# A change to a kernel

A Trainium2 kernel in Tile for eight cores. Each change is traced through the code before it is run; then its result is given, and at the end why.

## The inputs

From the reference program:

~~~python
D_MODEL = 1024
BATCH = 1
SEQ = 512
DEPTH = 1
MIX_WIDTH = 256
CONV_K = 3
GMLP_GROUPS = 4
GMLP_CHUNK = 128
HEAD_DIM = 64
SB_HEADS = MIX_WIDTH // HEAD_DIM
FOX_HEADS = MIX_WIDTH // HEAD_DIM
Q_BLOCK = 128
N_BRANCH = 4
FFN_HIDDEN = -(-8 * D_MODEL // (3 * 256)) * 256
EPS = 1e-6
IN_SPLIT_SIZES = (MIX_WIDTH, MIX_WIDTH, MIX_WIDTH, 2 * MIX_WIDTH, MIX_WIDTH, MIX_WIDTH, MIX_WIDTH,
                  MIX_WIDTH, MIX_WIDTH, MIX_WIDTH, FOX_HEADS, N_BRANCH * D_MODEL)
N_IN = sum(IN_SPLIT_SIZES)
kernel_name = 'hybrid_gated_conv_gmlp_stickbreak_fox'
_drawn_inputs = setup_float32
def setup_float32(seed: int = 0) -> dict:
    key = jax.random.key(0)
    ks = jax.random.split(key, 16)
    f32 = jnp.float32
    nrm = lambda k, shape: jax.random.normal(k, shape, f32)
    return {
        'x': nrm(ks[0], (BATCH, SEQ, D_MODEL)),
        'norm_mix_g': 1.0 + 0.05 * nrm(ks[1], (DEPTH, D_MODEL)),
        'w_in': nrm(ks[2], (DEPTH, D_MODEL, N_IN)) * D_MODEL ** -0.5,
        'w_conv': nrm(ks[3], (DEPTH, CONV_K, MIX_WIDTH)) * CONV_K ** -0.5,
        'w_spatial': nrm(ks[4], (DEPTH, GMLP_GROUPS, GMLP_CHUNK, GMLP_CHUNK)) * GMLP_CHUNK ** -0.5,
        'b_spatial': 1.0 + 0.1 * nrm(ks[5], (DEPTH, GMLP_GROUPS, GMLP_CHUNK)),
        'gmlp_ln_g': 1.0 + 0.05 * nrm(ks[6], (DEPTH, MIX_WIDTH)),
        'gmlp_ln_b': 0.02 * nrm(ks[7], (DEPTH, MIX_WIDTH)),
        'fox_q_norm_g': 1.0 + 0.05 * nrm(ks[8], (DEPTH, HEAD_DIM)),
        'fox_k_norm_g': 1.0 + 0.05 * nrm(ks[9], (DEPTH, HEAD_DIM)),
        'fox_forget_b': 2.0 + 0.5 * nrm(ks[10], (DEPTH, FOX_HEADS)),
        'w_branch': nrm(ks[11], (DEPTH, N_BRANCH, MIX_WIDTH, D_MODEL)) * MIX_WIDTH ** -0.5,
        'w_out': nrm(ks[12], (DEPTH, D_MODEL, D_MODEL)) * D_MODEL ** -0.5,
        'norm_ffn_g': 1.0 + 0.05 * nrm(ks[13], (DEPTH, D_MODEL)),
        'w_ffn_in': nrm(ks[14], (DEPTH, D_MODEL, 2 * FFN_HIDDEN)) * D_MODEL ** -0.5,
        'w_ffn_out': nrm(ks[15], (DEPTH, FFN_HIDDEN, D_MODEL)) * FFN_HIDDEN ** -0.5,
    }
def setup_float32(seed=0):
    import zlib
    import numpy as np
    out = dict(_drawn_inputs(seed))
    spreads = {}
    factors = {'gmlp_ln_g': 5.007,
     'gmlp_ln_b': 8.0,
     'fox_q_norm_g': 8.0,
     'fox_k_norm_g': 7.116,
     'b_spatial': 2.746,
     'norm_ffn_g': 2.722}
    for name, (base, spread) in spreads.items():
        noise = np.random.default_rng([zlib.crc32(name.encode()), seed]).standard_normal(out[name].shape)
        drawn = base * np.exp(spread * noise) if base else spread * noise
        out[name] = __import__('jax').numpy.asarray(drawn.astype(out[name].dtype))
    for name, factor in factors.items():
        out[name] = (out[name] * factor).astype(out[name].dtype)
    return out
def setup_inputs():
    return {k: jnp.asarray(v).astype(jnp.bfloat16) for k, v in setup_float32(0).items()}
~~~

## The kernel

This version passes the check below. Parts that the changes do not touch are left out, as marked.

~~~python
import ml_dtypes
import numpy as np
import concourse.bass as bass
from concourse import mybir
ALL = ("core_a", "core_b", "hbm")
PAIR = ("core_a", "core_b")
BF = mybir.dt.bfloat16
F32 = mybir.dt.float32
ACT = mybir.ActivationFunctionType
OP = mybir.AluOpType
AX = mybir.AxisListType
ET = mybir.EngineType
P = 128
NIN = 6916
HID = 2816
EPS = 1e-6
NEG = -1e30
def input_shard_spec():
    return {
# ... lines 20 to 26 left out
        "w_out": (None, None, ALL),
        "norm_ffn_g": (None, ALL),
        "w_ffn_out": (None, None, ALL),
# ... lines 30 to 48 left out
def kernel(tc, ins, outs):
# ... lines 50 to 52 left out
    pid_s = nc.sync.partition_id()
    pid_a = nc.scalar.partition_id()
    pid_v = nc.vector.partition_id()
    V_, S_, G_, T_ = nc.vector, nc.scalar, nc.gpsimd, nc.tensor
# ... lines 57 to 59 left out
    ):
        def st(shape, dt, name):
            return sb.tile(shape, dt, name=name)
        def pt(shape, dt, name, bank):
            return ps.tile(shape, dt, name=name, tag=f"bank{bank}", bufs=1)
        def mm(o, l, r, start=False, stop=False):
            T_.matmul(out=o, lhsT=l, rhs=r, start=start, stop=stop, skip_group_check=True)
        r_st = st([P, 8, 8], F32, "r_st")
        r_cv = st([P, 2, 512], BF, "r_cv")
        r_gm = st([P, 2, 512], BF, "r_gm")
        r_sb = st([64, 8, 256], BF, "r_sb")
        r_fx = st([64, 8, 256], BF, "r_fx")
        r_mg = [st([P, 8, 256], BF, f"r_mg{i}") for i in range(2)]
        r_h = [st([P, 8, 256], BF, f"r_h{i}") for i in range(2)]
        r_ss = [st([P, 8, 2], F32, f"r_ss{i}") for i in range(2)]
        HT = ((0, 128), (128, 128), (256, 96))
        r_hid = [[st([m, 8, 256], BF, f"r_hid{i}_{t}") for t, (_, m) in enumerate(HT)] for i in range(2)]
        r_o = [st([P, 8, P], BF, f"r_o{i}") for i in range(4)]
        shared = [r_st, r_cv, r_gm, r_sb, r_fx, *r_mg, *r_h, *r_ss, *r_hid[0], *r_hid[1], *r_o]
        with (
            tc.collective(replica_groups=[list(range(8))], shared_outs=[t[:] for t in shared], sems=len(shared)) as cc,
            tc.manual_schedule(engines={ET.PE, ET.Activation, ET.DVE, ET.Pool, ET.SP}),
        ):
            sems = {id(t): s for t, s in zip(shared, cc.sems)}
            def send(dst, src, pattern="R p f -> S p R f", **kw):
                inc = cc.remote_dma_broadcast_einops(dst[:], src, remote_sem=sems[id(dst)], repeat=pattern, **kw)
                cc.wait_inc(sems[id(dst)], inc, acquire=[dst[:]])
            dma = nc.sync.dma_start
            x = ins["x"][0]
            w_in = ins["w_in"][0].rearrange("(k p) n -> p k n", p=P)
            xt = [st([P, 1024], BF, f"x{c}") for c in range(4)]
            Wqk = st([P, 8, 128], BF, "Wqk")
            Wt = st([P, 8, 256], BF, "Wt")
            Wu = st([P, 8, 66], BF, "Wu")
            Wc = st([P, 8, 96], BF, "Wc")
            Wg = st([P, 8, 4, P], BF, "Wg")
            h64 = (pid_s // 2) * 64
            r32 = pid_s * 32
            def ldx(c):
                dma(out=xt[c][:], in_=x[c * P:(c + 1) * P, :])
            def ldw(t, c0, off, n):
                dma(out=t[:, :, c0:c0 + n], in_=w_in[:, :, bass.ds(off, n)])
            def ldg(n):
                dma(out=Wg[:, :, n, :], in_=w_in[:, :, bass.ds(pid_s * P + (2820 + 1024 * n), P)])
            def ld(shape, name, src):
                t = st(shape, BF, name)
                dma(out=t[:], in_=src)
                return t
            nmg = st([8, P], BF, "nmg")
            hold = {BF: st([1, 2], BF, "holdb"), F32: st([1, 2], F32, "holdf")}
            def after(t):
                dma(out=hold[t.dtype][:], in_=t[0:1, 0:2])
            ldx(0)
            ldx(1)
            dma(out=nmg[:], in_=ins["norm_mix_g"][0].rearrange("(k p) -> k p", p=P))
            ldx(2)
            ldx(3)
            ldw(Wqk, 0, h64 + 1280, 64)
            ldw(Wqk, 64, h64 + 1536, 64)
            ldw(Wu, 64, pid_s // 2 + 2816, 1)
            ldw(Wu, 0, r32 + 768, 32)
            ldw(Wu, 32, r32 + 1024, 32)
            mask = st([P, 1536], BF, "mask")
            mrow = mask_d[bass.ds(pid_s % 2, 1), :, :].rearrange("o p f -> p (o f)")
            dma(out=mask[:, 0:768], in_=mrow[:, 0:768])
            for i in range(4):
                ldw(Wt, 64 * i, h64 + (1792 + 256 * i), 64)
            bfg = ld([P, 1], "bfg", ins["fox_forget_b"][:, :].partition_broadcast(P))
            qg = ld([64, 1], "qg", ins["fox_q_norm_g"][:, :].rearrange("o t -> t o"))
            kg = ld([64, 1], "kg", ins["fox_k_norm_g"][:, :].rearrange("o t -> t o"))
            dma(out=mask[:, 768:1536], in_=mrow[:, 768:1536])
            for i in range(3):
                ldw(Wc, 32 * i, r32 + 256 * i, 32)
            ldg(0)
            wsp = ld([P, P], "wsp", ins["w_spatial"][0, 0])
            lng = ld([P, 32], "lng", ins["gmlp_ln_g"][:, :].partition_broadcast(P))
            lnb = ld([P, 32], "lnb", ins["gmlp_ln_b"][:, :].partition_broadcast(P))
            ldg(1)
            bsp = ld([P, 1], "bsp", ins["b_spatial"][0].rearrange("o t -> t o"))
            wconv = ld([32, 3], "wconv", ins["w_conv"][0].rearrange("k c -> c k"))
            gff = ld([P, 1], "gff", ins["norm_ffn_g"][:, :].rearrange("o t -> t o"))
            ident = st([P, P], BF, "ident")
            ones = st([P, P], BF, "ones")
            nones = st([P, P], BF, "nones")
# ... lines 144 to 157 stand in the diff
            qfT = st([66, 256], BF, "qfT")
            G_.memset(qfT[64:66, :], 1.0)
            xc = st([32, 514], F32, "xc")
            G_.memset(xc[:, 0:2], 0.0)
            kgf = st([66, 1], F32, "kgf")
            G_.memset(kgf[64:66, :], 1.0)
            wps = pt([P, 512], F32, "wps", 0)
            def warm(n):
# ... lines 166 to 177 stand in the diff
            V2 = st([P, 4, 2, 64], BF, "V2")
# ... lines 179 to 194 stand in the diff
                    T_.transpose(out=tps[c][:, k, :], in_=xs[c][:, k * P:(k + 1) * P], identity=ident[:])
            def evac(c, nd):
                sl = slice(c * P, (c + 1) * P)
                V_.tensor_tensor(out=xnT[:, 0:nd, sl], in0=tps[c][:, 0:nd, :], in1=gmx[:, 0:nd].unsqueeze(2).to_broadcast([P, nd, P]), op=OP.mult)
                for k in range(nd, 8):
                    S_.activation(out=xnT[:, k, sl], in_=tps[c][:, k, :], func=ACT.Copy, scale=gmx[:, k:k + 1])
            qk = pt([P, 512], F32, "qk", 3)
            uvf = pt([P, 4, 65], F32, "uvf", 6)
            tk = [None, None]
            def g1(c):
                sl = slice(c * P, (c + 1) * P)
                for k in range(8):
                    mm(qk[:, sl], Wqk[:, k, :], xnT[:, k, sl], k == 0, k == 7)
            def gu(c):
                for k in range(8):
                    mm(uvf[:, c, :], xnT[:, k, c * P:(c + 1) * P], Wu[:, k, 0:65], k == 0, k == 7)
            def g2(c):
                if c % 2 == 0:
                    tk[c // 2] = pt([P, 2, 256], F32, f"tk{c // 2}", 1 + c // 2)
                o = tk[c // 2][:, c % 2, :]
                for k in range(8):
                    mm(o, xnT[:, k, c * P:(c + 1) * P], Wt[:, k, :], k == 0, k == 7)
            xscale(0)
# ... lines 218 to 243 stand in the diff
            S_.mul(out=qT[:, 0:128], in_=qk[0:64, bass.ds(s_a, P)], mul=0.125)
            S_.mul(out=qT[:, 128:256], in_=qk[0:64, bass.ds(384 - s_a, P)], mul=0.125)
            uv = st([P, 4, 64], F32, "uv")
            usq = st([P, 4, 64], F32, "usq")
            S_.copy(out=uv[:], in_=uvf[:, :, 0:64])
            S_.activation(out=usq[:], in_=uvf[:, :, 0:64], func=ACT.Square)
            V_.scalar_tensor_tensor(out=usq[:], in0=usq[:], scalar=1.0 / 0.044715, in1=uv[:], op0=OP.add, op1=OP.mult)
            Z = [pt([P, 512], F32, "z0", 4), pt([P, 256], F32, "z1", 5)]
            zv = [Z[0][:, 0:256], Z[0][:, 256:512], Z[1][:, 0:128], Z[1][:, 128:256]]
            mm(Z[0][:], ident[:], mask[:, 0:512], True)
            mm(Z[1][:], ident[:], mask[:, 512:768], True)
            g2(0)
            for kb in range(4):
                mm(zv[kb], kT[:, kb * P:(kb + 1) * P], qT[:, :] if kb < 2 else qT[:, 128:256], False, True)
            spb = st([P, 768], BF, "spb")
            S_.activation(out=spb[:, 0:512], in_=Z[0][:], func=ACT.Softplus)
            S_.activation(out=spb[:, 512:768], in_=Z[1][:], func=ACT.Softplus)
            spf = st([P, 4], F32, "spf")
            S_.activation(out=spf[:].unsqueeze(2), in_=uvf[:, :, 64:65], func=ACT.Softplus, bias=nbf[:], scale=-1.0)
            sph = st([P, 2, 4], BF, "sph")
            V_.tensor_copy(out=sph[:, 0, :], in_=spf[:])
            V_.tensor_tensor(out=sph[:, 1, :], in0=spf[:], in1=sph[:, 0, :], op=OP.subtract)
# ... lines 266 to 280 stand in the diff
                                     in1=rsf[:, 4 * i + 2 * c:4 * i + 2 * c + 2].unsqueeze(2).to_broadcast([P, 2, 64]), op=OP.mult)
            def vcopy(i):
                S_.copy(out=V2[:, 2 * i:2 * i + 2, :, :], in_=tk[i][:].rearrange("p c (a d) -> p c a d", d=64)[:, :, 0:4:3, :])
            fnorm(0)
            sv = [spb[:, 0:256], spb[:, 256:512], spb[:, 512:640], spb[:, 640:768]]
            for kb in range(4):
                mm(zv[kb], negtri[:], sv[kb], False, True)
            mm(zv[0], nones[:], sv[1], False, True)
            for o, i in ((0, 2), (0, 3), (1, 2), (1, 3)):
                mm(zv[o][:, 128:256], nones[:], sv[i], False, True)
            mm(zv[2], nones[:], sv[3], False, True)
            Cp = pt([P, 4], F32, "Cp", 3)
            for hl in range(2):
                mm(Cp[:], tri[:], sph[:, hl, :], hl == 0)
            for c in range(3):
                for hl in range(2):
                    mm(Cp[:, c + 1:4], ones[:], sph[:, hl, c:c + 1].to_broadcast([P, 3 - c]), False, c == 2 and hl == 1)
            g2(2)
            Cf = st([P, 4], F32, "Cf")
            V_.tensor_copy(out=Cf[:], in_=Cp[:])
            V_.tensor_copy(out=qkn[:, :, 128:129], in_=Cf[:].unsqueeze(2))
            V_.tensor_tensor(out=qkn[:, :, 129:130], in0=Cf[:].unsqueeze(2), in1=qkn[:, :, 128:129], op=OP.subtract)
            ge2 = st([P, 4, 64], F32, "ge2")
            gl = st([P, 4, 64], F32, "gl")
            vst = st([P, 2, 4], F32, "vst")
            vsq = st([P, 4, 32], F32, "vsq")
            wsb = st([P, 768], BF, "wsb")
            S_.activation(out=ge2[:], in_=usq[:], func=ACT.Tanh, scale=0.7978845608028654 * 0.044715)
# ... lines 309 to 314 stand in the diff
            V_.tensor_reduce(out=vst[:, 1, :], in_=vsq[:], axis=AX.X, op=OP.add)
            vstf = vst[:].rearrange("p a c -> p (a c)")
            send(r_st, vstf)
            ldg(2)
            after(vstf)
            ldg(3)
            wbr = ins["w_branch"][0]
            wb01 = st([P, 2, 2, P], BF, "wb01")
# ... lines 323 to 330 stand in the diff
                qkp[i] = pt([66, 2, 256], BF, f"qkp{i}", 6 if i == 0 else 1)
                for c in range(2):
                    T_.transpose(out=qkp[i][0:64, 0, c * P:(c + 1) * P], in_=qkn[:, 2 * i + c, 0:64], identity=ident[:])
                for c in range(2):
# ... lines 335 to 355 stand in the diff
                S_.activation(out=pr[a][:], in_=L[a][:], func=ACT.Exp, bias=mx[:, a:a + 1], accum_out=sm[:, a:a + 1])
# ... lines 357 to 386 stand in the diff
            var = st([P, 4], F32, "var")
            rsv = st([P, 4], F32, "rsv")
# ... lines 389 to 473 stand in the diff
                sl = slice(256 * i, 256 * i + 256)
                if n < 2:
                    rb = (r_cv, r_gm)[n]
                    for j in range(2):
                        mm(bp[:], wb01[:, n, j, :], rb[:, j, sl], j == 0, j == 1)
                else:
                    rb = (r_sb, r_fx)[n - 2]
                    for b in range(2):
                        s = b if i == 0 else 1 - b
                        for h in range(4):
                            mm(bp[:, b * P:(b + 1) * P], wb23[:, n - 2, h, :], rb[:, 2 * h + s, i * P:(i + 1) * P], h == 0, h == 3)
                br[i][n] = bp
            mg = [st([P, 256], BF, f"mg{i}") for i in range(2)]
            gfh = st([P, 1], F32, "gfh")
            G_.tensor_scalar(out=gfh[:], in0=gff[:], scalar1=0.5, scalar2=None, op0=OP.mult)
            G_.tensor_tensor(out=ident2[:], in0=ident[:], in1=ident[:], op=OP.add)
            ORD = (2, 1, 3, 0)
            def combine(i):
                sl = slice(256 * i, 256 * i + 256)
                pn = [sb.tile([P, 256], BF, name=f"pn{n}", bufs=2) for n in range(4)]
                for n in ORD:
                    V_.scalar_tensor_tensor(out=pn[n][:], in0=gt[n][:, sl], scalar=1.0, in1=br[i][n][:], op0=OP.add, op1=OP.mult)
# ... lines 496 to 521 stand in the diff
            hps = [None, None]
            hsq = [None, None]
            def wres(i):
                hps[i] = pt([P, 256], F32, "hp", 6 + i)
                for c in range(2):
                    mm(hps[i][:, c * P:(c + 1) * P], xsl[:, 2 * i + c, :], ident2[:], c == 0)
            def wout(i):
                hp = hps[i]
                for k in range(8):
                    mm(hp[:], wo[:, k, :], r_mg[i][:, k, :], False, k == 7)
                hg = sb.tile([P, 256], BF, name="hg", bufs=2)
                hs = sb.tile([P, 256], BF, name="hs", bufs=2)
                V_.tensor_scalar(out=hg[:], in0=hp[:], scalar1=gfh[:], scalar2=None, op0=OP.mult)
                S_.activation(out=hs[:], in_=hp[:], func=ACT.Square, scale=0.5)
                S_.mul(out=hb[:, 256 * i:256 * i + 256], in_=hp[:], mul=0.5)
                hsq[i] = hs
                send(r_h[i], hg[:])
            def wss(i):
                ssp = pt([P, 2], F32, "ssp", 5)
                for c in range(2):
                    mm(ssp[:, c:c + 1], hsq[i][:, c * P:(c + 1) * P], ones[:, 0:1], True, True)
                sse = sb.tile([P, 2], F32, name="sse", bufs=2)
                V_.tensor_copy(out=sse[:], in_=ssp[:])
                send(r_ss[i], sse[:])
            def rnorm(i):
                ssh = sb.tile([P, 2], F32, name="ssh", bufs=2)
# ... lines 548 to 555 stand in the diff
            def rbcast(i, rhl):
                Rp = pt([P, 256], F32, "Rp", 5)
# ... lines 558 to 565 stand in the diff
                fp = pt([P, 256], F32, "fp", 1 + nfp[0] % 4)
                nfp[0] += 1
                for k in range(8):
                    mm(fp[0:m, :], wfi[:, k, g, m0:m0 + m], r_h[i][:, k, :], k == 0, k == 7)
                return fp
            def ffn_g(i, t, fp):
                m = HT[t][1]
                ga = sb.tile([P, 256], F32, name="ga", bufs=2)
                th = sb.tile([P, 256], F32, name="th", bufs=2)
                ga2 = sb.tile([P, 256], F32, name="ga2", bufs=2)
                sg = sb.tile([P, 256], F32, name="sg", bufs=2)
                V_.tensor_tensor(out=ga[0:m], in0=fp[0:m, :], in1=R[i][0:m], op=OP.mult)
                S_.activation(out=th[0:m], in_=ga[0:m], func=ACT.Tanh, scale=0.5)
                G_.tensor_tensor(out=ga2[0:m], in0=ga[0:m], in1=Rh[i][0:m], op=OP.mult)
                V_.scalar_tensor_tensor(out=sg[0:m], in0=th[0:m], scalar=1.0, in1=ga2[0:m], op0=OP.add, op1=OP.mult)
                return sg
            def ffn_u(i, t, fp, sg):
                m = HT[t][1]
                hid = sb.tile([m, 256], BF, name=f"hid{i}{t}")
                V_.tensor_tensor(out=hid[:], in0=fp[0:m, :], in1=sg[0:m], op=OP.mult)
                send(r_hid[i][t], hid[:])
            wres(0)
            wres(1)
# ... lines 589 to 616 stand in the diff
                ffn_u(1, t, ffn_mm(1, t, 1), sg)
            ov = out[0].rearrange("(c p) (r d) -> c p r d", p=P, d=P)
            op_ = [pt([P, P], F32, f"op{c}", (6, 7, 5, 1)[c]) for c in range(4)]
            def ffo(c, t):
                if t == 0:
                    mm(op_[c][:], hb[:, c * P:(c + 1) * P], ident[:], True)
                for r in range(8):
                    mm(op_[c][:], r_hid[c // 2][t][:, r, (c % 2) * P:(c % 2 + 1) * P], wfo[t][:, r, :], False, t == 2 and r == 7)
            def fin(c):
                fo = sb.tile([P, P], BF, name="fo", bufs=4)
                S_.copy(out=fo[:], in_=op_[c][:])
                send(r_o[c], fo[:])
                dma(out=ov[c], in_=r_o[c][:])
            for c in range(2):
                for t in range(3):
                    ffo(c, t)
                fin(c)
            for t in range(2):
                ffo(2, t)
                ffo(3, t)
            for c in (2, 3):
                ffo(c, 2)
                fin(c)
~~~

## The check

Each version is built for the chip and then run in the instruction-level simulator with its race detector on. The run must end, and the outputs must be finite and agree with the reference within bounds. A version can fail by a data race, a semaphore race, a deadlock, NaN or inf, wrong values, a read of memory that it has not written, or a refusal by the build. The simulator fills memory that was never written with NaN and refuses most reads of bytes that still belong to an earlier tile. Tile gives a tile its slot at its first write; tiles of one tag take their slots in the order in which the code first writes them, while other ready work may be reordered; a deadlock over slots is found when the kernel is built. The race detector takes semaphore waits and drains, with what follows from them, as order. Queue order serves between TensorE's matmuls and transposes, except in the row-tile case below; on another engine it does not order a compute instruction's write after an earlier compute instruction's read, whatever the distance. It also counts as data races, when nothing orders them, two engines on one PSUM bank and 32-partition quadrant, reads included; two matmuls from different row tiles of one tiling mode into one bank and quadrant; and two Pool instructions in which different Q7 cores both read or both write the same 16 partitions, the cores being counted from each operand's start partition. A wait on an engine's compute instruction covers its earlier compute instructions. Most reads of SBUF or PSUM bytes last written under another tensor's name are refused, padding included.

## Change 1, to the kernel above

~~~diff
--- before.py
+++ after.py
@@ -144,14 +144,12 @@
             negtri = st([P, P], BF, "negtri")
             tri = st([P, P], BF, "tri")
             ident2 = st([P, P], BF, "ident2")
-            nhalf = st([P, 8], F32, "nhalf")
             wrm = st([P, 512], BF, "wrm")
             def sel(o, i, op, base, cm, step):
                 G_.affine_select(out=o, in_=i, compare_op=op, fill=0.0, base=base, pattern=[[step, P]], channel_multiplier=cm)
             G_.memset(ones[:], 1.0)
             V_.memset(wrm[:], 0.0)
             sel(ident[:], ones[:], OP.is_equal, 0, 1, -1)
-            G_.memset(nhalf[:], -0.5)
             G_.memset(nones[:], -1.0)
             sel(negtri[:], nones[:], OP.is_ge, 0, 1, -1)
             sel(tri[:], ones[:], OP.is_ge, 0, -1, 1)
@@ -166,12 +164,17 @@
                 for _ in range(n):
                     mm(wps[:], wrm[:, 0:P], wrm[:], True, True)
             warm(10)
+            s_a = (pid_a % 2) * P
+            s_v = (pid_v % 2) * P
+            junk = st([1, 4], F32, "junk")
+            V_.tensor_copy(out=junk[:, 0:1], in_=wrm[0:1, bass.ds(s_v, 1)])
+            S_.activation(out=junk[:, 1:2], in_=wrm[0:1, 0:1], func=ACT.Softplus)
+            S_.copy(out=junk[:, 2:3], in_=wrm[0:1, bass.ds(s_a, 1)])
             gmp = pt([P, 8], BF, "gmp", 4)
             T_.transpose(out=gmp[:], in_=nmg[:], identity=ident[0:8, 0:8])
             gmx = st([P, 8], F32, "gmx")
             V_.tensor_copy(out=gmx[:], in_=gmp[:])
             ssx = st([P, 4], F32, "ssx")
-            msx = st([P, 4], F32, "msx")
             rsx = st([P, 4], F32, "rsx")
             xnT = st([P, 8, 512], BF, "xnT")
             xs = [st([P, 1024], BF, f"xs{c}") for c in range(4)]
@@ -179,16 +182,15 @@
             for c in range(4):
                 sq = sb.tile([P, 1024], BF, name="sqx", bufs=2)
                 S_.activation(out=sq[:], in_=xt[c][:], func=ACT.Square, accum_out=ssx[:, c:c + 1])
-                G_.tensor_scalar(out=msx[:, c:c + 1], in0=ssx[:, c:c + 1], scalar1=1.0 / 1024, scalar2=EPS, op0=OP.mult, op1=OP.add)
-                G_.tensor_tensor(out=rsx[:, c:c + 1], in0=msx[:, c:c + 1], in1=nhalf[:, 0:1], op=OP.pow)
-            G_.tensor_copy(out=kgf[0:64, :], in_=kg[:])
+                G_.tensor_scalar(out=rsx[:, c:c + 1], in0=ssx[:, c:c + 1], scalar1=1024 * EPS, scalar2=-0.5, op0=OP.add, op1=OP.pow)
+            G_.tensor_scalar(out=kgf[0:64, :], in0=kg[:], scalar1=8.0, scalar2=None, op0=OP.mult)
             qgf = st([64, 1], F32, "qgf")
-            G_.tensor_scalar(out=qgf[:], in0=qg[:], scalar1=0.125, scalar2=None, op0=OP.mult)
+            G_.tensor_scalar(out=qgf[:], in0=qg[:], scalar1=1.0, scalar2=None, op0=OP.mult)
             nbf = st([P, 1], F32, "nbf")
             G_.tensor_scalar(out=nbf[:], in0=bfg[:], scalar1=-1.0, scalar2=None, op0=OP.mult)
             tps = [None] * 4
             def xscale(c):
-                V_.tensor_scalar(out=xs[c][:], in0=xt[c][:], scalar1=rsx[:, c:c + 1], scalar2=None, op0=OP.mult)
+                V_.tensor_scalar(out=xs[c][:], in0=xt[c][:], scalar1=rsx[:, c:c + 1], scalar2=32.0, op0=OP.mult, op1=OP.mult)
             def tp(c):
                 tps[c] = pt([P, 8, P], BF, f"tp{c}", 1 + c % 2)
                 for k in range(8):
@@ -218,26 +220,24 @@
             xscale(1)
             tp(0)
             warm(2)
-            evac(0, 8)
+            evac(0, 7)
             tp(1)
             warm(2)
             xscale(2)
-            evac(1, 5)
+            evac(1, 6)
             g1(0)
             tp(2)
             xscale(3)
-            evac(2, 4)
+            evac(2, 6)
             g1(1)
             tp(3)
-            evac(3, 4)
+            evac(3, 6)
             gu(0)
             g1(2)
             gu(1)
             g1(3)
             gu(2)
             gu(3)
-            s_a = (pid_a % 2) * P
-            s_v = (pid_v % 2) * P
             kT = st([64, 512], BF, "kT")
             qT = st([64, 256], BF, "qT")
             V_.tensor_copy(out=kT[:], in_=qk[64:128, :])
@@ -266,15 +266,13 @@
             g2(1)
             sqf = st([P, 4, 128], F32, "sqf")
             ssf = st([P, 8], F32, "ssf")
-            msf = st([P, 8], F32, "msf")
             rsf = st([P, 8], F32, "rsf")
             qkn = st([P, 4, 130], BF, "qkn")
             def fnorm(i):
                 j = slice(4 * i, 4 * i + 4)
                 S_.activation(out=sqf[:, 2 * i:2 * i + 2, :], in_=tk[i][:, :, 64:192], func=ACT.Square)
                 V_.tensor_reduce(out=ssf[:, j], in_=sqf[:, 2 * i:2 * i + 2, :].rearrange("p c (h d) -> p (c h) d", d=64), axis=AX.X, op=OP.add)
-                V_.tensor_scalar(out=msf[:, j], in0=ssf[:, j], scalar1=1.0 / 64, scalar2=EPS, op0=OP.mult, op1=OP.add)
-                G_.tensor_tensor(out=rsf[:, j], in0=msf[:, j], in1=nhalf[:, 0:4], op=OP.pow)
+                G_.tensor_scalar(out=rsf[:, j], in0=ssf[:, j], scalar1=64 * EPS, scalar2=-0.5, op0=OP.add, op1=OP.pow)
             def fscale(i):
                 for c in range(2):
                     V_.tensor_tensor(out=qkn[:, 2 * i + c, 0:128].rearrange("p (h d) -> p h d", d=64), in0=tk[i][:, c, 64:192].rearrange("p (h d) -> p h d", d=64),
@@ -309,6 +307,7 @@
             S_.activation(out=wsb[:, 0:512], in_=Z[0][:], func=ACT.Exp)
             S_.activation(out=wsb[:, 512:768], in_=Z[1][:], func=ACT.Exp)
             vcopy(0)
+            fscale(0)
             V_.scalar_tensor_tensor(out=gl[:], in0=ge2[:], scalar=1.0, in1=uv[:], op0=OP.add, op1=OP.mult)
             V_.tensor_reduce(out=vst[:, 0, :], in_=gl[:, :, 32:64], axis=AX.X, op=OP.add)
             V_.tensor_tensor(out=vsq[:], in0=gl[:, :, 32:64], in1=gl[:, :, 32:64], op=OP.mult)
@@ -323,8 +322,6 @@
             wb23 = st([64, 2, 4, P], BF, "wb23")
             for n in range(2):
                 dma(out=wb01[:, n, :, :], in_=wbr[n].rearrange("(p j) d -> p j d", j=2))
-            fscale(0)
-            g2(3)
             kfT = st([66, 512], BF, "kfT")
             qkp = [None, None]
             def ftrans(i):
@@ -335,21 +332,24 @@
                     T_.transpose(out=qkp[i][:, 1, c * P:(c + 1) * P], in_=qkn[:, 2 * i + c, 64:130], identity=ident[:])
             def fevac(i):
                 o = s_v if i == 0 else 128 - s_v
+                S_.activation(out=kfT[:, 256 * i:256 * i + 256], in_=qkp[i][:, 1, :], func=ACT.Copy, scale=kgf[:])
                 V_.tensor_scalar(out=qfT[0:64, i * P:(i + 1) * P], in0=qkp[i][0:64, 0, bass.ds(o, P)], scalar1=qgf[:], scalar2=None, op0=OP.mult)
-                S_.activation(out=kfT[:, 256 * i:256 * i + 256], in_=qkp[i][:, 1, :], func=ACT.Copy, scale=kgf[:])
             ftrans(0)
+            g2(3)
+            fevac(0)
             fnorm(1)
-            fevac(0)
             vcopy(1)
             L = [None, None]
             pr = [st([P, 256], BF, "pr0"), st([P, 512], BF, "pr1")]
             mx = st([P, 2], F32, "mx")
             sm = st([P, 2], F32, "sm")
             ri = st([P, 2], F32, "ri")
-            def flogits(a):
+            def fmask(a):
                 n = 256 * (a + 1)
                 L[a] = pt([P, n], F32, f"l{a}", 7 if a == 0 else 3)
                 mm(L[a][:], ident[:], mask[:, 768 + 256 * a:768 + 256 * a + n], True)
+            def flogits(a):
+                n = 256 * (a + 1)
                 mm(L[a][:], qfT[:, a * P:(a + 1) * P], kfT[:, 0:n], False, True)
             def fmax(a):
                 V_.tensor_reduce(out=mx[:, a:a + 1], in_=L[a][:], axis=AX.X, op=OP.max, negate=True)
@@ -357,30 +357,23 @@
             def fdiv(a):
                 V_.reciprocal(out=ri[:, a:a + 1], in_=sm[:, a:a + 1])
                 V_.tensor_scalar(out=pr[a][:], in0=pr[a][:], scalar1=ri[:, a:a + 1], scalar2=None, op0=OP.mult)
+            fmask(0)
+            flogits(0)
+            fmask(1)
+            cvp = pt([96, 512], F32, "cvp", 4)
+            for k in range(8):
+                mm(cvp[:], Wc[:, k, :], xnT[:, k, :], k == 0, k == 7)
             wv = [wsb[:, 0:256], wsb[:, 256:512], wsb[:, 512:640], wsb[:, 640:768]]
             ysb_p = pt([64, 256], F32, "ysb_p", 5)
             for kb in range(4):
                 mm(ysb_p[:] if kb < 2 else ysb_p[:, 128:256], V2[:, kb, 0, :], wv[kb], kb == 0, kb == 3)
+            fmax(0)
             ysb = st([64, 256], BF, "ysb")
             S_.copy(out=ysb[:], in_=ysb_p[:])
-            flogits(0)
-            send(r_sb, ysb[:])
-            after(ysb)
-            for n in range(2):
-                dma(out=wb23[:, n, :, :], in_=wbr[2 + n].rearrange("(h p) d -> p h d", p=64))
-            xsl = st([P, 4, P], BF, "xsl")
-            dma(out=xsl[:], in_=x[:, bass.ds(pid_s * P, P)].rearrange("(c p) d -> p c d", p=P))
-            wo = st([P, 8, P], BF, "wo")
-            dma(out=wo[:], in_=ins["w_out"][0].rearrange("(k p) d -> p k d", p=P))
-            cvp = pt([96, 512], F32, "cvp", 4)
-            for k in range(8):
-                mm(cvp[:], Wc[:, k, :], xnT[:, k, :], k == 0, k == 7)
             wsm = st([P, P], BF, "wsm")
             G_.affine_select(out=wsm[:], in_=wsp[:], compare_op=OP.is_ge, fill=0.0, base=0, pattern=[[-1, P]], channel_multiplier=1)
             bsf = st([P, 1], F32, "bsf")
             wcf = st([32, 3], F32, "wcf")
-            G_.tensor_copy(out=wcf[:], in_=wconv[:])
-            G_.tensor_scalar(out=bsf[:], in0=bsp[:], scalar1=0.5, scalar2=None, op0=OP.mult)
             vs8 = st([P, 8], F32, "vs8")
             mu = st([P, 4], F32, "mu")
             mu2 = st([P, 4], F32, "mu2")
@@ -389,85 +382,99 @@
             vn = st([P, 4, 32], F32, "vn")
             vnb = st([P, 4, 32], BF, "vnb")
             bc = [P, 4, 32]
-            fmax(0)
+            fscale(1)
             V_.tensor_reduce(out=vs8[:], in_=r_st[:].rearrange("p r c -> p c r"), axis=AX.X, op=OP.add)
             V_.tensor_scalar(out=mu[:], in0=vs8[:, 0:4], scalar1=1.0 / 256, scalar2=None, op0=OP.mult)
             V_.scalar_tensor_tensor(out=mu2[:], in0=vs8[:, 0:4], scalar=1.0 / 65536, in1=vs8[:, 0:4], op0=OP.mult, op1=OP.mult)
             V_.scalar_tensor_tensor(out=var[:], in0=vs8[:, 4:8], scalar=1.0 / 256, in1=mu2[:], op0=OP.mult, op1=OP.subtract)
-            V_.tensor_scalar(out=var[:], in0=var[:], scalar1=0.0, scalar2=4 * EPS, op0=OP.max, op1=OP.add)
-            G_.tensor_tensor(out=rsv[:], in0=var[:], in1=nhalf[:, 0:4], op=OP.pow)
-            fscale(1)
-            V_.tensor_tensor(out=vn[:], in0=gl[:, :, 32:64], in1=mu[:].unsqueeze(2).to_broadcast(bc), op=OP.subtract)
-            V_.tensor_tensor(out=vn[:], in0=vn[:], in1=lng[:].unsqueeze(1).to_broadcast(bc), op=OP.mult)
+            V_.tensor_scalar(out=var[:], in0=var[:], scalar1=0.0, scalar2=None, op0=OP.max)
+            G_.tensor_scalar(out=rsv[:], in0=var[:], scalar1=4 * EPS, scalar2=-0.5, op0=OP.add, op1=OP.pow)
+            send(r_sb, ysb[:])
+            G_.tensor_copy(out=wcf[:], in_=wconv[:])
+            G_.tensor_scalar(out=bsf[:], in0=bsp[:], scalar1=0.5, scalar2=None, op0=OP.mult)
+            after(ysb)
+            for n in range(2):
+                dma(out=wb23[:, n, :, :], in_=wbr[2 + n].rearrange("(h p) d -> p h d", p=64))
+            xsl = st([P, 4, P], BF, "xsl")
+            dma(out=xsl[:], in_=x[:, bass.ds(pid_s * P, P)].rearrange("(c p) d -> p c d", p=P))
+            wo = st([P, 8, P], BF, "wo")
+            dma(out=wo[:], in_=ins["w_out"][0].rearrange("(k p) d -> p k d", p=P))
             ftrans(1)
             fevac(1)
             fdiv(0)
+            V_.tensor_tensor(out=vn[:], in0=gl[:, :, 32:64], in1=mu[:].unsqueeze(2).to_broadcast(bc), op=OP.subtract)
+            V_.tensor_tensor(out=vn[:], in0=vn[:], in1=lng[:].unsqueeze(1).to_broadcast(bc), op=OP.mult)
             V_.tensor_tensor(out=vn[:], in0=vn[:], in1=rsv[:].unsqueeze(2).to_broadcast(bc), op=OP.mult)
             V_.tensor_tensor(out=vnb[:], in0=vn[:], in1=lnb[:].unsqueeze(1).to_broadcast(bc), op=OP.add)
             gt = [st([P, 512], BF, f"gt{n}") for n in range(4)]
-            def gate_mm(n, i, bank):
-                gp = pt([P, 256], F32, "gp", bank)
-                for k in range(8):
-                    mm(gp[:], Wg[:, k, n, :], xnT[:, k, 256 * i:256 * i + 256], k == 0, k == 7)
-                return gp
-            def gate_act(gp, n, i):
-                S_.activation(out=gt[n][:, 256 * i:256 * i + 256], in_=gp[:], func=ACT.Tanh, scale=0.5)
             gp = [[None] * 4 for _ in range(2)]
-            gp[0][0] = gate_mm(0, 0, 5)
+            def gate_mm(n, i, bank, ks=range(8)):
+                if ks[0] == 0:
+                    gp[i][n] = pt([P, 256], F32, "gp", bank)
+                for k in ks:
+                    mm(gp[i][n][:], Wg[:, k, n, :], xnT[:, k, 256 * i:256 * i + 256], k == 0, k == 7)
+            def gate_act(n, i):
+                S_.activation(out=gt[n][:, 256 * i:256 * i + 256], in_=gp[i][n][:], func=ACT.Tanh, scale=0.5)
+            PTp = pt([P, 7, P], BF, "PTp", 2)
+            T_.transpose(out=PTp[:, 6, :], in_=wsm[:], identity=ident[:])
+            wsT = st([P, P], BF, "wsT")
+            S_.mul(out=wsT[:], in_=PTp[:, 6, :], mul=0.5)
+            cc_ = st([32, 512], F32, "cc_")
+            S_.copy(out=cc_[:], in_=cvp[32:64, :])
+            gate_mm(0, 0, 5, range(4))
             flogits(1)
             fmax(1)
-            PTp = pt([P, 7, P], BF, "PTp", 2)
-            T_.transpose(out=PTp[:, 6, :], in_=wsm[:], identity=ident[:])
+            gate_mm(0, 0, 5, range(4, 8))
             for kb in range(2):
                 T_.transpose(out=PTp[:, kb, :], in_=pr[0][:, kb * P:(kb + 1) * P], identity=ident[:])
-            wsT = st([P, P], BF, "wsT")
-            S_.mul(out=wsT[:], in_=PTp[:, 6, :], mul=0.5)
             mxp = pt([P, 4, 32], F32, "mxp", 6)
             mm(mxp[:], wsT[:], vnb[:], True, True)
             yg = st([P, 4, 32], BF, "yg")
             V_.scalar_tensor_tensor(out=yg[:], in0=mxp[:], scalar=bsf[:], in1=gl[:, :, 0:32], op0=OP.add, op1=OP.mult)
-            cc_ = st([32, 512], F32, "cc_")
-            S_.copy(out=cc_[:], in_=cvp[32:64, :])
-            gp[0][1] = gate_mm(1, 0, 7)
+            PT = st([P, 6, P], BF, "PT")
+            S_.copy(out=PT[:, 0:2, :], in_=PTp[:, 0:2, :])
             fdiv(1)
+            gate_mm(1, 0, 7, range(6))
             for kb in range(4):
                 T_.transpose(out=PTp[:, 2 + kb, :], in_=pr[1][:, kb * P:(kb + 1) * P], identity=ident[:])
-            PT = st([P, 6, P], BF, "PT")
-            S_.copy(out=PT[:, 0:2, :], in_=PTp[:, 0:2, :])
             V_.tensor_copy(out=PT[:, 2:6, :], in_=PTp[:, 2:6, :])
-            gate_act(gp[0][0], 0, 0)
-            gate_act(gp[0][1], 1, 0)
+            gate_act(0, 0)
             ygT_p = pt([32, 512], BF, "ygT_p", 1)
             for c in range(4):
                 T_.transpose(out=ygT_p[:, c * P:(c + 1) * P], in_=yg[:, c, :], identity=ident[:])
             ygT = st([32, 512], BF, "ygT")
-            V_.tensor_copy(out=ygT[:], in_=ygT_p[:])
+            S_.copy(out=ygT[:], in_=ygT_p[:])
             send(r_gm, ygT[:], "R (i j) f -> S (R i) j f", sizes={"j": 2})
-            gp[0][2] = gate_mm(2, 0, 5)
+            gate_mm(1, 0, 7, range(6, 8))
             yfx_p = pt([64, 256], F32, "yfx_p", 3)
             for kb in range(4):
                 mm(yfx_p[:] if kb < 2 else yfx_p[:, 128:256], V2[:, kb, 1, :], PT[:, kb:kb + 3:2, :] if kb < 2 else PT[:, kb + 2, :], kb == 0, kb == 3)
             yfx = st([64, 256], BF, "yfx")
             S_.copy(out=yfx[:], in_=yfx_p[:])
             send(r_fx, yfx[:])
+            gate_act(1, 0)
             V_.tensor_tensor(out=xc[:, 2:514], in0=cvp[64:96, :], in1=cc_[:], op=OP.mult)
             cva = st([32, 512], F32, "cva")
-            V_.tensor_scalar(out=cva[:], in0=xc[:, 0:512], scalar1=wcf[:, 0:1], scalar2=None, op0=OP.mult)
+            S_.mul(out=cva[:], in_=xc[:, 0:512], mul=wcf[:, 0:1])
             V_.scalar_tensor_tensor(out=cva[:], in0=xc[:, 1:513], scalar=wcf[:, 1:2], in1=cva[:], op0=OP.mult, op1=OP.add)
             V_.scalar_tensor_tensor(out=cva[:], in0=xc[:, 2:514], scalar=wcf[:, 2:3], in1=cva[:], op0=OP.mult, op1=OP.add)
             ycv = st([32, 512], BF, "ycv")
             V_.tensor_tensor(out=ycv[:], in0=cva[:], in1=cvp[0:32, :], op=OP.mult)
             send(r_cv, ycv[:], "R (i j) f -> S (R i) j f", sizes={"j": 2})
-            gp[0][3] = gate_mm(3, 0, 7)
-            gate_act(gp[0][2], 2, 0)
-            gate_act(gp[0][3], 3, 0)
+            gate_mm(2, 0, 5)
+            gate_act(2, 0)
+            gate_mm(3, 0, 7)
+            gate_act(3, 0)
             wfi_d = ins["w_ffn_in"][0].rearrange("(k p) n -> p k n", p=P)
             wfi = st([P, 8, 2, 352], BF, "wfi")
             def ldf(g, kh):
                 dma(out=wfi[:, 4 * kh:4 * kh + 4, g, :], in_=wfi_d[:, 4 * kh:4 * kh + 4, bass.ds(pid_s * 352 + g * HID, 352)])
-            after(ycv)
+            after(yfx)
             ldf(0, 0)
             ldf(0, 1)
+            after(ycv)
+            ldf(1, 0)
+            ldf(1, 1)
             br = [[None] * 4 for _ in range(2)]
             def branch(i, n):
                 bp = pt([P, 256], F32, f"br{n}", (4, 3, 1, 2)[n])
@@ -496,26 +503,31 @@
                     if n != ORD[0]:
                         V_.tensor_tensor(out=(pn[ORD[0]] if n != 0 else mg[i])[:], in0=pn[ORD[0]][:], in1=pn[n][:], op=OP.add)
                 send(r_mg[i], mg[i][:])
-            gp[1][0] = gate_mm(0, 1, 5)
-            gate_act(gp[1][0], 0, 1)
+            gate_mm(0, 1, 5)
+            gate_act(0, 1)
             branch(0, 2)
-            gp[1][1] = gate_mm(1, 1, 6)
-            gate_act(gp[1][1], 1, 1)
+            gate_mm(1, 1, 6)
+            gate_act(1, 1)
             for n in ORD[1:]:
                 branch(0, n)
             combine(0)
-            gp[1][2] = gate_mm(2, 1, 7)
-            gate_act(gp[1][2], 2, 1)
+            after(mg[0])
+            wfo_d = ins["w_ffn_out"][0].rearrange("(r q) d -> q r d", q=352)
+            wfo = [st([m, 8, P], BF, f"wfo{t}") for t, (_, m) in enumerate(HT)]
+            def ldo(t):
+                m0, m = HT[t]
+                dma(out=wfo[t][:], in_=wfo_d[m0:m0 + m])
+            ldo(0)
+            ldo(2)
+            gate_mm(2, 1, 7)
+            gate_act(2, 1)
             branch(1, 2)
             branch(1, 1)
-            gp[1][3] = gate_mm(3, 1, 5)
-            gate_act(gp[1][3], 3, 1)
+            gate_mm(3, 1, 5)
+            gate_act(3, 1)
             branch(1, 3)
             branch(1, 0)
             combine(1)
-            after(mg[0])
-            ldf(1, 0)
-            ldf(1, 1)
             hb = st([P, 512], BF, "hb")
             R = [st([P, 256], F32, f"R{i}") for i in range(2)]
             Rh = [st([P, 256], F32, f"Rh{i}") for i in range(2)]
@@ -548,8 +560,7 @@
                 rsh = sb.tile([P, 2], F32, name="rsh", bufs=2)
                 rhl = sb.tile([P, 2, 2], BF, name="rhl", bufs=2)
                 V_.tensor_reduce(out=ssh[:], in_=r_ss[i][:].rearrange("p r c -> p c r"), axis=AX.X, op=OP.add)
-                V_.tensor_scalar(out=ssh[:], in0=ssh[:], scalar1=1.0 / 1024, scalar2=EPS, op0=OP.mult, op1=OP.add)
-                G_.tensor_tensor(out=rsh[:], in0=ssh[:], in1=nhalf[:, 0:2], op=OP.pow)
+                G_.tensor_scalar(out=rsh[:], in0=ssh[:], scalar1=1024 * EPS, scalar2=-0.5, op0=OP.add, op1=OP.pow)
                 V_.tensor_copy(out=rhl[:, 0, :], in_=rsh[:])
                 V_.tensor_tensor(out=rhl[:, 1, :], in0=rsh[:], in1=rhl[:, 0, :], op=OP.subtract)
                 return rhl
@@ -558,8 +569,8 @@
                 for c in range(2):
                     for hl in range(2):
                         mm(Rp[:, c * P:(c + 1) * P], rhl[:, hl, c:c + 1].to_broadcast([P, P]), ident[:], hl == 0, hl == 1)
-                S_.copy(out=R[i][:], in_=Rp[:])
-                S_.mul(out=Rh[i][:], in_=Rp[:], mul=0.5)
+                S_.mul(out=R[i][:], in_=Rp[:], mul=32.0)
+                S_.mul(out=Rh[i][:], in_=Rp[:], mul=16.0)
             nfp = [0]
             def ffn_mm(i, t, g):
                 m0, m = HT[t]
@@ -589,28 +600,26 @@
             wout(0)
             warm(3)
             wss(0)
-            warm(3)
+            warm(4)
             wout(1)
             rhl0 = rnorm(0)
             f00 = ffn_mm(0, 0, 0)
             wss(1)
+            after(hb)
+            ldo(1)
             f01 = ffn_mm(0, 0, 1)
             rbcast(0, rhl0)
-            after(hb)
-            wfo_d = ins["w_ffn_out"][0].rearrange("(r q) d -> q r d", q=352)
-            wfo = [st([m, 8, P], BF, f"wfo{t}") for t, (_, m) in enumerate(HT)]
-            for t, (m0, m) in enumerate(HT):
-                dma(out=wfo[t][:], in_=wfo_d[m0:m0 + m])
             ffn_u(0, 0, f01, ffn_g(0, 0, f00))
-            for t in range(1, 3):
-                fg = ffn_mm(0, t, 0)
-                sg = ffn_g(0, t, fg)
-                if t == 2:
-                    rhl1 = rnorm(1)
-                fu = ffn_mm(0, t, 1)
-                ffn_u(0, t, fu, sg)
-                if t == 2:
-                    rbcast(1, rhl1)
+            fg = ffn_mm(0, 1, 0)
+            sg = ffn_g(0, 1, fg)
+            rhl1 = rnorm(1)
+            fu = ffn_mm(0, 1, 1)
+            ffn_u(0, 1, fu, sg)
+            fg = ffn_mm(0, 2, 0)
+            rbcast(1, rhl1)
+            sg = ffn_g(0, 2, fg)
+            fu = ffn_mm(0, 2, 1)
+            ffn_u(0, 2, fu, sg)
             for t in range(3):
                 fg = ffn_mm(1, t, 0)
                 sg = ffn_g(1, t, fg)
~~~

### Trace

1. Hunks in order.
- `nhalf` and its memset go.
- `s_a`, `s_v` move up; `junk` [1,4] F32 gets one V copy and two S writes. `msx` goes.
- `rsx` becomes one Pool add/pow; `kgf` is scaled by 8, `qgf` by 1.0, and `xscale` gains 32.0.
- The `evac` splits become 7, 6, 6, 6.
- `msf` goes and `rsf` is one Pool op.
- `fscale(0)` moves up; `g2(3)` (bank 2) moves behind `ftrans(0)`; `fevac` swaps its S and V lines.
- `flogits` splits into `fmask` and `flogits` (banks 7, 3). `cvp` (4) now comes before `ysb_p` (5), and `send(r_sb)` moves later.
- `gate_mm` gets `ks` and is run in parts (banks 5, 7). `PTp` (2) is first written by the `wsm` transpose. `ygT` and the first `cva` line move to S.
- Weight loads `ldf`, `ldo` move on the SP queue.
- `rnorm` and `rbcast` are rescaled and reordered.

2. Do the factors agree? x: (ss+1024·EPS)^-0.5 · 32 = (ss/1024+EPS)^-0.5. Fox: (ss+64·EPS)^-0.5 is 1/8 of the old `rsf`; q had 0.125 and now has 1.0, so 8·0.125 matches; k has 8.0. Rows 64:66 of `kfT` hold C, not scaled by `rsf`, and `kgf[64:66]` is still 1.0 from its memset, since the new write covers only `kgf[0:64]`. `rsv`: max with 0, then +4·EPS, then pow: the same value. `rnorm`: `R` times 32 and `Rh` times 16, half of it. All equal the old numbers.

3. Does any printed line still read `nhalf`, `msx` or `msf`? The users were the pow lines for `rsx`, `rsf`, `rsv`, `rsh`, and each is replaced. Lines 20-26, 30-48, 50-52 and 57-59 are left out but precede these names.

4. `junk`. `wrm` is memset whole by V before `warm(10)`. The offset is `s_v` = 0 or 128, width 1, inside 512. Columns 0, 1, 2 are disjoint bytes, and no line reads `junk`. Softplus(0) is finite. `s_a`/`s_v` are still defined before `qT` and `fevac`.

5. Operand legality. The Pool tensor_scalars read `ssx`, `ssf`, `var`, `ssh`, all SBUF, so the no-PSUM rule for that engine holds. The V lines with two SBUF inputs (`cva` with `xc`, `vn` with the broadcast operands) start at partition 0 on both sides, so the different-quadrant hang described in the Trainium skill's "VectorE: DVE Perf Modes" does not arise. `S_.mul(..., mul=wcf[:, 0:1])` passes a [32,1] F32 operand; ScalarE takes scale as a per-partition pointer. Whether the helper `mul` forwards it is not printed. `S_.activation(... scale=gmx[:, k:k + 1])` is the same hardware operation. A small doubt stays.

6. Front of the fox path. `fscale(0)` reads `tk[0]` and `rsf[0:4]`, both written by then, and writes `qkn[:,0:2,0:128]`. Columns 128:130 were written earlier on V. `ftrans(0)` puts `qkp0` in bank 6, whose former tile `uvf` was last read by the `spf` activation, earlier. `g2(3)` starts with k == 0 in bank 2 while `g2(2)` has a finished sum in the other half. "PSUM — Partial Sum Buffer" in the Trainium skill says such a start clears bits, not data, and nothing adds to that half again, so it survives. `fnorm(1)` and `vcopy(1)` follow.

7. `fevac`: S now reads bank 6 first, then V. Two readers of one bank and quadrant would collide if unordered; Tile serialises any same-bank pair from two engines within a tensor.

8. Mask and logits. `fmask(0)`: bank 7, start True over 256 columns; `flogits(0)` adds, and `kfT[:,0:256]` is from `fevac(0)`. `fmask(1)`: bank 3, 512 columns, where `Cp` was read by the `Cf` copy long before. Between `fmask(1)` and `flogits(1)`, TensorE writes banks 4 (`cvp`), 5 (`ysb_p`, half a gate), 1 (`ftrans(1)`) and 2 (`wsm`). Does any start hit bank 3? None, so its bits stay set and `flogits(1)` adds to the mask. `kfT[:,256:512]` comes from `fevac(1)` before it.

9. Slots: is some old tile accessed after its successor's first write?
- Bank 4: Z0 (last Exp into `wsb`), `cvp` (last read `ycv`), `br0`.
- Bank 5: Z1, `ysb_p` (S copy to `ysb`), gate(0,0), gate(2,0), gate(0,1), gate(3,1); each `gate_act` stands before the next gate.
- Bank 7: `l0` (Exp in `fmax(0)`), gate(1,0), gate(3,0), gate(2,1), `hp` 1; `gate_act(1, 0)` precedes `gate_mm(3, 0, 7)`.
- Bank 2: `tk1` (last `fscale(1)`), `PTp` (last V copy to `PT[:,2:6]`), `br3`.
- Bank 1: `tk0`, `qkp1` (`fevac(1)`), `ygT_p` (S copy), `br2`.
- Bank 3: `l1` (Exp in `fmax(1)`), `yfx_p`, `br1`.
- Bank 6: `qkp0`, `mxp` (`yg`), gate(1,1), `hp` 0.
None goes backwards.

10. Split gates. gate(0,0): `range(4)` has ks[0] = 0 and creates the tile, k=0 starts; `range(4, 8)` has ks[0] = 4, keeps it and ends at k=7. gate(1,0): 0..5, then 6 and 7. Bank 7 and bank 5 see no other write in between. Full calls run 0..7 as before.

11. `PTp`: slot 6 is transposed, S reads it into `wsT`, T writes 0,1, S copies 0:2, T writes 2..5, V copies 2:6. Transposes write 128 bf16 elements per run from an aligned start, so they do not disturb other slots. Mixed-engine accesses of the bank are serialised. `PT` is complete before `yfx_p`.

12. Convolution: `xc[:, 0:2]` from memset and 2:514 from V come before S reads 0:512; V then updates `cva`, a tracked dependency. `wcf` and `bsf` are written after `send(r_sb)` but before their readers.

13. Sends and loads. Every send precedes its receiver's reads in the same order on all cores: `r_st` is sent before `vs8`, and `r_sb` is sent after `rsv`, which needs only `r_st`. No core waits for something a peer sends later. `after(yfx)`, `after(ycv)`, `after(mg[0])`, `after(hb)` each follow their writer; `hb[0:1,0:2]` is from `wout(0)`. wfi's four pieces and wfo's 0, 2, 1 are all loaded before `ffn_mm` and `ffo`.

14. FFN tail. fp banks go 1,2,3,4,1,2 for i=0; `f00` in bank 1 is read by `ffn_g(0,0)` before (0,2,0) takes it. Bank 5: ssp0, ssp1, Rp0, Rp1, each read before the next. `rbcast(1)` writes `R[1]`, while `ffn_g(0,2)` reads `R[0]`. `rnorm(1)` stands behind `wss(1)`'s send. Two-deep tags see at most one live pair. SBUF shrinks by three small tiles against one added.

15. Weighing. No race, slot cycle or scale error follows from the printed lines. The riskiest new access is the gap between `fmask(1)` and `flogits(1)` in bank 3; it is closed by `yfx_p = pt([64, 256], F32, "yfx_p", 3)` standing after `fmax(1)`. What remains is acceptance of the pointer operand of `S_.mul` and of Pool's add/pow pair. The forecast is that the version passes.

Verdict before the run: it passes the check (chance of passing: 87 in 100).

### Result

The version was refused by the build.

~~~text
AssertionError: tensor_scalar on nc.gpsimd: op0=add and op1=pow must each be one of bypass, add, subtract, mult, max, min, is_equal, is_gt, is_ge, is_le, is_lt, the Pool engine's TENSOR_SCALAR op set (neuron-cc: NCC_IXCG966 "Instruction engine check failed (Pool)"; a bit-vector op pair is a Vector-engine-only form there, NCC_IBIR766). not_equal and the bit-vector ops run on nc.vector.tensor_scalar; divide, pow, mod and abs_max on neither engine's tensor_scalar
~~~

## Trying a fix

The message refuses `tensor_scalar` on `nc.gpsimd` with `op0=add` and `op1=pow`: add is in the Pool set it lists, but pow is not, and it says pow runs on neither engine's `tensor_scalar`. Change 1 wrote this pair at four places: `rsx` (`1024 * EPS`), `rsf` (`64 * EPS`), `rsv` (`4 * EPS`) and `rsh` (`1024 * EPS`). The build meets the line of `rsx` first. Before the change each power was a Pool `tensor_tensor` against `nhalf`, a form that the build took; the change removed that tile with its memset. A repair can supply the exponent as a tensor again, at all four places. The rescaled sums can stay: the 32, 16 and 8 factors need only (sum + constant)^-0.5. Moving the pair to VectorE would be refused as well. One helper does the add, then the power in place, so `msx` and `msf` stay removed.

~~~diff
--- before.py
+++ after.py
@@ -145,4 +145,8 @@
             tri = st([P, P], BF, "tri")
             ident2 = st([P, P], BF, "ident2")
+            nhalf = st([P, 8], F32, "nhalf")
+            def rpow(o, i, e, n):
+                G_.tensor_scalar(out=o, in0=i, scalar1=e, scalar2=None, op0=OP.add)
+                G_.tensor_tensor(out=o, in0=o, in1=nhalf[:, 0:n], op=OP.pow)
             wrm = st([P, 512], BF, "wrm")
             def sel(o, i, op, base, cm, step):
@@ -151,4 +155,5 @@
             V_.memset(wrm[:], 0.0)
             sel(ident[:], ones[:], OP.is_equal, 0, 1, -1)
+            G_.memset(nhalf[:], -0.5)
             G_.memset(nones[:], -1.0)
             sel(negtri[:], nones[:], OP.is_ge, 0, 1, -1)
@@ -183,5 +188,5 @@
                 sq = sb.tile([P, 1024], BF, name="sqx", bufs=2)
                 S_.activation(out=sq[:], in_=xt[c][:], func=ACT.Square, accum_out=ssx[:, c:c + 1])
-                G_.tensor_scalar(out=rsx[:, c:c + 1], in0=ssx[:, c:c + 1], scalar1=1024 * EPS, scalar2=-0.5, op0=OP.add, op1=OP.pow)
+                rpow(rsx[:, c:c + 1], ssx[:, c:c + 1], 1024 * EPS, 1)
             G_.tensor_scalar(out=kgf[0:64, :], in0=kg[:], scalar1=8.0, scalar2=None, op0=OP.mult)
             qgf = st([64, 1], F32, "qgf")
@@ -273,5 +278,5 @@
                 S_.activation(out=sqf[:, 2 * i:2 * i + 2, :], in_=tk[i][:, :, 64:192], func=ACT.Square)
                 V_.tensor_reduce(out=ssf[:, j], in_=sqf[:, 2 * i:2 * i + 2, :].rearrange("p c (h d) -> p (c h) d", d=64), axis=AX.X, op=OP.add)
-                G_.tensor_scalar(out=rsf[:, j], in0=ssf[:, j], scalar1=64 * EPS, scalar2=-0.5, op0=OP.add, op1=OP.pow)
+                rpow(rsf[:, j], ssf[:, j], 64 * EPS, 4)
             def fscale(i):
                 for c in range(2):
@@ -389,5 +394,5 @@
             V_.scalar_tensor_tensor(out=var[:], in0=vs8[:, 4:8], scalar=1.0 / 256, in1=mu2[:], op0=OP.mult, op1=OP.subtract)
             V_.tensor_scalar(out=var[:], in0=var[:], scalar1=0.0, scalar2=None, op0=OP.max)
-            G_.tensor_scalar(out=rsv[:], in0=var[:], scalar1=4 * EPS, scalar2=-0.5, op0=OP.add, op1=OP.pow)
+            rpow(rsv[:], var[:], 4 * EPS, 4)
             send(r_sb, ysb[:])
             G_.tensor_copy(out=wcf[:], in_=wconv[:])
@@ -561,5 +566,5 @@
                 rhl = sb.tile([P, 2, 2], BF, name="rhl", bufs=2)
                 V_.tensor_reduce(out=ssh[:], in_=r_ss[i][:].rearrange("p r c -> p c r"), axis=AX.X, op=OP.add)
-                G_.tensor_scalar(out=rsh[:], in0=ssh[:], scalar1=1024 * EPS, scalar2=-0.5, op0=OP.add, op1=OP.pow)
+                rpow(rsh[:], ssh[:], 1024 * EPS, 2)
                 V_.tensor_copy(out=rhl[:, 0, :], in_=rsh[:])
                 V_.tensor_tensor(out=rhl[:, 1, :], in0=rsh[:], in1=rhl[:, 0, :], op=OP.subtract)
~~~

All four powers use the Pool `tensor_tensor` form that passed before, and every add is in the listed set. Both Pool instructions of a pair start at partition 0, so each Q7 core keeps its partitions, and Tile orders the in-place step. `nhalf` returns at its old size, while `msx` and `msf` stay out, so SBUF should fit. The refusal may have hidden a second fault, the likeliest being the pointer operand of `S_.mul` or the reordered banks; the printed order shows none. Chance of passing: 84 in 100.

The patched version passed the check.

The run confirms that the check accepts the four split powers, and the pointer operand of `S_.mul` and the bank order that the forecast doubted; the patched version was not run on a chip. The patch cures the fault for the check. It gives up the single Pool instruction per power and the removal of `nhalf`; the rest of the change stays. The in-place form and the hunks were tested together.

## Why change 1 failed

The rule comes from the message: the Pool engine takes a `tensor_scalar` only if both of its ops are in a fixed set, and the power is outside it. Before the change these lines were safe because the `tensor_scalar` held only mult, add or max, and the power stood alone in `G_.tensor_tensor(..., in1=nhalf[...], op=OP.pow)`. The message names no output; each of the four sites broke the rule alone.

On a chip. The build refuses this version, so no program exists and nothing reaches a chip.

The trace in hindsight. Step 5 went wrong. It asked of the new Pool lines only where their operands lie ("all SBUF, so the no-PSUM rule for that engine holds") and never whether `tensor_scalar` takes `pow`. Step 15 named "Pool's add/pow pair" as a remaining doubt, yet forecast a pass. Its other doubt, the pointer operand of `S_.mul`, was unfounded for the check: the patched version keeps that line and passes.

The printed code gave a hint. All four sites of the kernel before the change form the base in a `tensor_scalar` with mult/add or max/add, then take the power as a `tensor_tensor` against `nhalf`, a tile memset to -0.5 for nothing else. A spare constant tile where an immediate would do suggests that the immediate form is not available. It does not prove the rule, which the message states.

Step 14's "three small tiles against one added" is right for the failing version. Step 2's scale arithmetic is borne out by the patched version, which keeps those constants.

To carry over. When a change puts an ALU op into either place of a `tensor_scalar`, check that op against the instruction's op set on its engine, not only the operands' memory. An op that the engine takes in `tensor_tensor`, as Pool takes `pow` here, may be refused in `tensor_scalar`. A constant tile kept solely to feed the old form is a reason to suspect that the immediate form is refused.
